# A change to a kernel

A Trainium2 kernel in raw Bass. Each change is traced through the code before it is run; then its result is given, and at the end why.

## The inputs

From the reference program:

~~~python
D_MODEL = 1024
BATCH = 1
SEQ = 256
DEPTH = 2
CHUNK = 64
LOOKBACK_CHUNKS = 8
BAND = (LOOKBACK_CHUNKS + 1) * CHUNK
N_MIXERS = 2
N_HEADS = 16
HEAD_DIM = D_MODEL // N_HEADS
MAX_REL = 128
N_REL = 2 * MAX_REL + 1
SSM_GROUP = 16
SSM_GROUPS = D_MODEL // SSM_GROUP
SSM_STATE = 64
DT_MIN = 1e-3
DT_MAX = 1e-1
N_EXPERT_GROUPS = 4
EXPERTS_PER_GROUP = 8
N_EXPERTS = N_EXPERT_GROUPS * EXPERTS_PER_GROUP
TOP_K = 2
D_EXPERT = D_MODEL // 4
RMS_EPS = 1e-6
NEG_BIG = -1e30
kernel_name = "interleaved_chunkattn_s5_hiermoe"
_drawn_inputs = setup_inputs
def setup_inputs(seed: int = 0) -> dict:
    key = jax.random.key(seed)
    ks = jax.random.split(key, 24)
    n_attn = (DEPTH + 1) // 2
    n_ssm = DEPTH // 2
    D, F = D_MODEL, D_EXPERT
    nrm = jax.random.normal
    f32 = jnp.float32
    log_step = jax.random.uniform(ks[5], (n_ssm, SSM_GROUPS), f32,
                                  float(np.log(DT_MIN)), float(np.log(DT_MAX)))
    lam_im_base = jnp.pi * jnp.arange(SSM_STATE, dtype=f32)
    return {
        "x": nrm(ks[0], (BATCH, SEQ, D), f32),
        "norm_mix": 1.0 + 0.02 * nrm(ks[1], (DEPTH, D), f32),
        "norm_ffn": 1.0 + 0.02 * nrm(ks[2], (DEPTH, D), f32),
        "norm_final": 1.0 + 0.02 * nrm(ks[3], (D,), f32),
        "attn_w_qkv": nrm(ks[4], (n_attn, D, 3 * D), f32) * D ** -0.5,
        "attn_w_o": nrm(ks[6], (n_attn, D, D), f32) * D ** -0.5,
        "attn_rel_bias": 0.1 * nrm(ks[7], (n_attn, N_HEADS, N_REL), f32),
        "ssm_lambda_re": -0.5 + 0.01 * nrm(ks[8], (n_ssm, SSM_GROUPS, SSM_STATE), f32),
        "ssm_lambda_im": lam_im_base + 0.01 * nrm(ks[9], (n_ssm, SSM_GROUPS, SSM_STATE), f32),
        "ssm_log_step": log_step,
        "ssm_b_re": nrm(ks[10], (n_ssm, SSM_GROUPS, SSM_STATE, SSM_GROUP), f32) * (2 * SSM_GROUP) ** -0.5,
        "ssm_b_im": nrm(ks[11], (n_ssm, SSM_GROUPS, SSM_STATE, SSM_GROUP), f32) * (2 * SSM_GROUP) ** -0.5,
        "ssm_c_re": nrm(ks[12], (n_ssm, SSM_GROUPS, SSM_GROUP, SSM_STATE), f32) * SSM_STATE ** -0.5,
        "ssm_c_im": nrm(ks[13], (n_ssm, SSM_GROUPS, SSM_GROUP, SSM_STATE), f32) * SSM_STATE ** -0.5,
        "ssm_d": nrm(ks[14], (n_ssm, D), f32),
        "ssm_w_out": nrm(ks[15], (n_ssm, D, 2 * D), f32) * D ** -0.5,
        "moe_w_group_router": nrm(ks[16], (DEPTH, D, N_EXPERT_GROUPS), f32) * D ** -0.5,
        "moe_b_group_router": 0.01 * nrm(ks[17], (DEPTH, N_EXPERT_GROUPS), f32),
        "moe_w_expert_router": nrm(ks[18], (DEPTH, N_EXPERT_GROUPS, D, EXPERTS_PER_GROUP), f32) * D ** -0.5,
        "moe_b_expert_router": 0.01 * nrm(ks[19], (DEPTH, N_EXPERT_GROUPS, EXPERTS_PER_GROUP), f32),
        "moe_w_gate": nrm(ks[20], (DEPTH, N_EXPERTS, D, F), f32) * D ** -0.5,
        "moe_w_up": nrm(ks[21], (DEPTH, N_EXPERTS, D, F), f32) * D ** -0.5,
        "moe_w_down": nrm(ks[22], (DEPTH, N_EXPERTS, F, D), f32) * F ** -0.5,
    }
def setup_inputs(seed=0):
    import zlib
    import numpy as np
    out = dict(_drawn_inputs(seed))
    spreads = {}
    factors = {}
    for name, (base, spread) in spreads.items():
        noise = np.random.default_rng([zlib.crc32(name.encode()), seed]).standard_normal(out[name].shape)
        drawn = base * np.exp(spread * noise) if base else spread * noise
        out[name] = __import__('jax').numpy.asarray(drawn.astype(out[name].dtype))
    for name, factor in factors.items():
        out[name] = (out[name] * factor).astype(out[name].dtype)
    return out
~~~

## The kernel

This version passes the check below. Parts that the changes do not touch are left out, as marked.

~~~python
from contextlib import ExitStack
import numpy as np
import concourse.bass as bass
from concourse import mybir
F32 = mybir.dt.float32
F32R = mybir.dt.float32r
I32 = mybir.dt.int32
ALU = mybir.AluOpType
ACT = mybir.ActivationFunctionType
AX = mybir.AxisListType
P = 128
D = 1024
T = 256
TT = T // P
KT = D // P
H, HD = 16, 64
HP = H // 2
CH = 64
MAXREL = 128
NREL = 2 * MAXREL + 1
G, GC, NS = 64, 16, 64
ST = G * NS // P
NCH = T // CH
EG, EPG = 4, 8
E = EG * EPG
F = D // 4
FT = F // P
CAP = 64
WINDOWS = T // CAP
QUAD = 4
QS = QUAD * CAP
NQ = E // QUAD
NR = EG + E
EPS = 1e-6
NEG = -1e30
RING = 4
SLOT = 3 * D * F // P
REV = 2 * T - 1 - P
WCOL = D // RING
HPS = WCOL // P
UNITS = 6
GU = 2 * D * F // P
WARM = {"start": 6, "norm": 7, "choice": 5, "ranks": 2, "state-space norm": 8, "last loads": 3}
TURNS = (2, 4)
def trunk_program(nc, a, out):
    ctx = ExitStack()
    with ctx:
        base = (nc.sbuf_base + 63) // 64 * 64
        where = [base]
        def fixed(name, shape, dt=F32):
            n = int(np.prod(shape[1:])) * 4
            t = nc.alloc_sbuf_tensor_at(name, shape, dt, offset=where[0])
            where[0] += (n + 63) // 64 * 64
            return t
        def sem(name):
            return ctx.enter_context(nc.semaphore(name))
# ... lines 57 to 68 left out
        before = fixed("before", [P, P])
# ... lines 70 to 86 left out
        def at(name, shape, off, dt=F32):
            return nc.alloc_sbuf_tensor_at(name, shape, dt, offset=arena + 4 * off)
        qk = at("qk", [P, 2, 4, T], 0)
        v = at("v", [P, 2, TT, WCOL], 2048)
        oT = at("oT", [P, KT, T], 3072)
# ... lines 92 to 126 left out
        def down_banks(r):
            return slice(2, 4) if r else slice(6, 8)
        def glu_bank(u):
            return (6, 7, 0, 1, 2, 3, 6, 7)[u]
        ps = ctx.enter_context(nc.psum_tensor("ps", [P, 8, 512], F32))
        rev_dram = nc.dram_tensor("rev_bias", (H, REV), F32).ap()
# ... lines 133 to 149 left out
        s_done, nmax_ready, exp_done, p_ready, pt_done, pt_evac_a = (
            sem(n) for n in ("s_done", "nmax_ready", "exp_done", "p_ready", "pt_done", "pt_evac_a"))
        o_done, o_evac = sem("o_done"), sem("o_evac")
        proj_done, proj_added = sem("proj_done"), sem("proj_added")
# ... lines 154 to 190 left out
        def full_before(layer):
            return 48 + 16 + layer * (NQ * 32 + 32)
# ... lines 193 to 195 left out
            def __init__(self, eng, s, start=0):
                self.eng, self.s, self.start, self.n = eng, s, start, 0
            def __call__(self, ins):
                self.n += 1
                ins.then_inc(self.s, 1)
                self.eng.wait_ge(self.s, self.start + self.n)
        @block.sync
        def _(sp):
# ... lines 204 to 207 left out
            def load_qkv(s):
                for i in range(3):
                    sp.dma_start(ring[:, s, :].rearrange("p (i k n) -> p i k n", i=3, k=KT)[:, i],
                                 wqkv[:, :, i * D + s * WCOL:i * D + (s + 1) * WCOL]).then_inc(slot_full[s], 16)
            load_qkv(0)
            sp.wait_ge(rev_stored, 16)
# ... lines 214 to 244 left out
            def gate_up(layer, e, s, full):
                for i, w in enumerate((wg, wu)):
                    src = w[:, bass.ds(E * layer + e, 1), :].rearrange("p o n -> p (o n)")
                    sp.dma_start(ring[:, s, i * n_mat:(i + 1) * n_mat], src).then_inc(full[s], 16)
            def down(layer, e, s, full):
                src = wd[:, bass.ds(E * layer + e, 1), :].rearrange("p o n -> p (o n)")
                sp.dma_start(ring[:, s, GU:SLOT], src).then_inc(full[s], 16)
            def experts(layer):
                S = main[layer]
# ... lines 254 to 265 left out
                R = more[layer]
# ... lines 267 to 276 left out
            for s in range(RING):
                sp.wait_ge(slot_free[s], 1)
                sp.dma_start(ring[:, s, 0:KT * WCOL].rearrange("p (k n) -> p k n", k=KT),
                             wo[:, :, s * WCOL:(s + 1) * WCOL]).then_inc(slot_full[s], 16)
                down(0, s, s, down_full)
            experts(0)
# ... lines 283 to 297 left out
        def _(pool):
            pc = Chain(pool, pool_chain)
            def load_normw(i):
                pool.wait_ge(xn_ready, 2 * i)
                pool.dma_start(normw[:], norms[i].rearrange("(o d) -> o d", o=1).to_broadcast([P, D]))\
                    .then_inc(normw_loaded, 16)
            G_ = nc.gpsimd
            def discretise():
# ... lines 306 to 309 left out
                def by_group(ap):
                    return ap.rearrange("s (g p) -> s g p", g=2)
# ... lines 312 to 317 left out
                MAGIC = float(1.5 * 2 ** 23)
# ... lines 319 to 327 left out
                PI = float(np.nextafter(np.float32(np.pi), np.float32(0)))
                pc(G_.tensor_scalar(d[:, 6, :], ang, -PI, PI, ALU.max, ALU.min))
                pc(G_.tensor_scalar(t2, d[:, 6, :], 0.0, -2.0, ALU.min, ALU.mult))
                pc(G_.tensor_tensor(t1, d[:, 6, :], t2, ALU.add))
                G_.tensor_scalar(d[:, 7, :], t1, -1.0, float(np.pi / 2), ALU.mult, ALU.add).then_inc(ang_ready, 1)
                pool.wait_ge(ang_sin, 1)
                pool.wait_ge(step_exp, 2)
# ... lines 335 to 340 left out
                pc(G_.tensor_tensor(t2, li, li, ALU.mult))
                G_.tensor_tensor(den, t1, t2, ALU.add).then_inc(den_ready, 1)
                pool.wait_ge(inv_ready, 1)
                pc(G_.tensor_tensor(t1, nre, lr, ALU.mult))
# ... lines 345 to 429 left out
            for o in range(KT):
                pool.wait_ge(z_ready, o + 1)
                def by_tile(ap):
                    return ap.rearrange("p (k j t) -> p j k t", k=NCH, t=CH)
# ... lines 434 to 448 left out
                pool.wait_ge(q4_ready, o + 1)
                nc.gpsimd.tensor_tensor(q1, q1, q4[:], ALU.add).then_inc(q_ready, 1)
            pool.wait_ge(bu_used, 2 * KT)
            pool.wait_ge(z_ready, KT)
# ... lines 453 to 455 left out
        def _(act):
# ... lines 457 to 461 left out
            def norm_root(i):
                act.wait_ge(ms_ready, i + 1)
                nc.scalar.activation(small[:, 2, :], small[:, 1, :], ACT.Sqrt).then_inc(rms_ready, 1)
            def turn_evac(i):
                for g in range(4):
                    act.wait_ge(tr_done, 4 * i + g + 1)
                    tt, half = divmod(g, 2)
                    nc.scalar.copy(xnT[:, 4 * half:4 * half + 4, tt * P:(tt + 1) * P],
                                   ps[:, g % 2, :].rearrange("p (k t) -> p k t", k=4))\
                      .then_inc(tr_evac, 1)
            norm_root(0)
            turn_evac(0)
            def evac_qkv(u):
                s, c = divmod(u, UNITS)
                act.wait_ge(qkv_done, u + 1)
                src = ps[:, u % 3, 0:WCOL]
                dst = qk[:, s % 2, c, :] if c < 4 else v[:, s % 2, c - 4, :]
                if c < HPS:
                    dst = dst.rearrange("p (t q) -> p t q", t=TT)
                    src = src.rearrange("p (t q) -> p t q", t=TT)[:, :, ::-1]
                nc.scalar.copy(dst, src).then_inc(qkv_evac, 1)
            def exps(hp):
                act.wait_ge(nmax_ready, hp + 1)
                for h in range(2):
                    for qt in range(2):
                        w = slice(0, P) if qt == 0 else slice(P, 3 * P)
                        sl = s_sb[:, hp % 2, h, w]
                        nc.scalar.activation(sl, sl, ACT.Exp, bias=stat[:, 0, hp % 2, h, qt:qt + 1],
                                             accum_out=stat[:, 1, hp % 2, h, qt:qt + 1]).then_inc(exp_done, 1)
            def evac_pT(hp):
                act.wait_ge(pt_done, hp + 1)
                nc.scalar.copy(pT[:], ps[:, 5:7, 0:3 * P]).then_inc(pt_evac_a, 1)
            def evac_o(hp):
                act.wait_ge(o_done, hp + 1)
                nc.scalar.copy(oT[:, hp, :].rearrange("p (t q) -> p t q", t=TT),
                               ps[:, 7, 0:T].rearrange("p (t q) -> p t q", t=TT)[:, :, ::-1]).then_inc(o_evac, 1)
# ... lines 498 to 517 left out
            def take_gathered(S, n, us):
                for u in us:
                    act.wait_ge(S.gath_done, 4 * n + u + 1)
                    nc.scalar.copy(xg[:, 2 * u:2 * u + 2, :], ps[:, u % 2, :].rearrange("p (c s) -> p c s", c=2))\
                      .then_inc(S.xg_evac, 1)
            def take_turned(S, n):
                act.wait_ge(S.turn_done, n + 1)
                nc.scalar.copy(pickT[:], ps[:, 5, :].rearrange("p (r t) -> p r t", r=2)).then_inc(S.pt_evac, 1)
# ... lines 526 to 544 left out
            def moe_start(S, n):
                take_gathered(S, n, range(4))
                take_turned(S, n)
            def layer_moe(layer):
                i = 2 * layer + 1
                norm_root(i)
                turn_evac(i)
                for tt in range(TT):
                    act.wait_ge(xn_ready, 2 * i + tt + 1)
                    nc.scalar.copy(xh[:, tt, :], xn[:, tt, :]).then_inc(xh_ready, 1)
                act.wait_ge(logit_done, layer + 1)
                nc.scalar.copy(logT[0:NR, :], ps[0:NR, 2, 0:T]).then_inc(logit_evac, 1)
                act.wait_ge(glog_ready, layer + 1)
                nc.scalar.activation(gexp[:], gexp[:], ACT.Exp).then_inc(gexp_done, 1)
                act.wait_ge(e2_ready, layer + 1)
                nc.scalar.activation(small[:, 9, :], small[:, 8, :], ACT.Exp).then_inc(e2_done, 1)
                moe_start(main[layer], 0)
                with act.Fori(0, NQ - 1) as it:
                    moe_act(main[layer], it, False)
                moe_act(main[layer], NQ - 1, True)
                act.wait_ge(count_ready, layer + 1)
                most = act.value_load(count_i[0:1, layer:layer + 1], min_val=0, max_val=T)
                with act.If(most > CAP):
                    with act.Fori(0, WINDOWS - 1) as w:
                        moe_start(more[layer], w * NQ)
                        with act.Fori(0, NQ - 1) as it:
                            moe_act(more[layer], w * NQ + it, False)
                        moe_act(more[layer], w * NQ + NQ - 1, True)
                act.nop()
# ... lines 574 to 576 left out
            def gelu(o):
                act.wait_ge(gelu_in, o + 1)
                nc.scalar.activation(yT[:, o, :], yb[:, o % 2, :], ACT.Gelu_apprx_tanh).then_inc(gelu_done, 1)
            def gate(u):
                act.wait_ge(glu_done, u + 1)
                if u >= 2:
                    act.wait_ge(glu_added, u - 1)
                nc.scalar.activation(sig[:, u % 2, :], ps[:, glu_bank(u), WCOL:2 * WCOL], ACT.Sigmoid).then_inc(sig_done, 1)
            for o in range(KT):
                gelu(o)
            for u in range(2 * RING):
                gate(u)
            layer_moe(1)
            norm_root(4)
        @block.vector
        def _(dve):
            lk = Chain(dve, dve_chain)
            V = nc.vector
            def norm(i):
                ss, ms, rt, r0, t0, t1, rs = (small[:, j, :] for j in (0, 1, 2, 3, 4, 5, 6))
                for tt in range(TT):
                    lk(V.tensor_tensor_reduce(out=xn[:, tt, :], in0=x[:, tt, :], in1=x[:, tt, :], scale=1.0, scalar=0.0,
                                              op0=ALU.mult, op1=ALU.add, accum_out=ss[:, tt:tt + 1]))
                V.tensor_scalar(ms, ss, 1.0 / D, EPS, ALU.mult, ALU.add).then_inc(ms_ready, 1)
                dve.wait_ge(rms_ready, i + 1)
                lk(V.reciprocal(r0, rt))
                lk(V.tensor_tensor(t0, r0, r0, ALU.mult))
                lk(V.tensor_tensor(t1, t0, ms, ALU.mult))
                lk(V.tensor_scalar(t0, t1, -0.5, 1.5, ALU.mult, ALU.add))
                lk(V.tensor_tensor(rs, r0, t0, ALU.mult))
                if i:
                    dve.wait_ge(normw_loaded, 16 * i)
                else:
                    dve.wait_ge(normw0_loaded, 16)
                for tt in range(TT):
# ... lines 612 to 617 left out
            dve.wait_ge(x_loaded, 16)
            norm(0)
            dve.wait_ge(bias_loaded, 32)
            for col in (P - CH, 3 * P - CH):
                lk(V.memset(bias[P - CH:P, :, col:col + CH], NEG))
            def att_norm(hp):
                b = hp % 2
                dve.wait_ge(exp_done, 4 * hp + 4)
                lk(V.reciprocal(stat[:, 2, b], stat[:, 1, b]))
                for qt, w in ((0, slice(0, P)), (1, slice(P, 3 * P))):
                    n = w.stop - w.start
                    V.tensor_tensor(s_sb[:, b, :, w], s_sb[:, b, :, w],
                                    stat[:, 2, b, :, qt:qt + 1].to_broadcast([P, 2, n]), ALU.mult).then_inc(p_ready, 1)
            def att_max(hp):
                b = hp % 2
                dve.wait_ge(s_done, hp + 1)
                if hp >= 2:
                    dve.wait_ge(pt_done, hp - 1)
                lk(V.scalar_tensor_tensor(out=s_sb[:, b], in0=ps[:, 3:5, 0:3 * P], scalar=HD ** -0.5,
                                          in1=bias[:, 2 * hp:2 * hp + 2, :], op0=ALU.mult, op1=ALU.add))
                lk(V.tensor_reduce(stat[:, 0, b, :, 0:1], s_sb[:, b, :, 0:P], AX.X, ALU.max, negate=True))
                V.tensor_reduce(stat[:, 0, b, :, 1:2], s_sb[:, b, :, P:3 * P], AX.X, ALU.max, negate=True)\
                 .then_inc(nmax_ready, 1)
            for hp in range(0, HP, HPS):
                att_max(hp)
                att_max(hp + 1)
                att_norm(hp)
                att_norm(hp + 1)
            for u in range(2 * RING):
                s, tt = divmod(u, 2)
                dve.wait_ge(proj_done, u + 1)
                xs = x[:, tt, s * WCOL:(s + 1) * WCOL]
                V.tensor_tensor(xs, xs, ps[:, u % 3, 0:WCOL], ALU.add).then_inc(proj_added, 1)
            dve.wait_ge(proj_added, 2 * RING)
            dve.wait_ge(den_ready, 1)
            V.reciprocal(disc[:, 0, :], disc[:, 5, :]).then_inc(inv_ready, 1)
            def routing(layer):
                def bc(ap, n):
                    return ap.unsqueeze(2).to_broadcast([P, TT, n])
                r0, r1, r2, r3, r4, r5 = (route[:, j] for j in range(6))
                v0, v1, v2, v3 = (small[:, j, :] for j in (7, 8, 9, 10))
                m1 = small[:, 11, :]
                gl, el = glog[:, :, 0:EG], glog[:, :, EG:]
                for tt in range(TT):
                    dve.wait_ge(xh_ready, 2 * layer + tt + 1)
                    V.tensor_tensor(xl[:, tt, :], xn[:, tt, :], xh[:, tt, :].bitcast(F32), ALU.subtract).then_inc(xl_ready, 1)
                dve.wait_ge(logits_turned, layer + 1)
                lk(V.tensor_tensor(glog[:], ps[:, 4, 0:TT * NR].rearrange("p (t n) -> p t n", t=TT),
                                   router_b[:, layer].unsqueeze(1).to_broadcast([P, TT, NR]), ALU.add))
                lk(V.tensor_reduce(v0.unsqueeze(2), gl, AX.X, ALU.max))
                V.tensor_tensor(gexp[:], gl, bc(v0, EG), ALU.subtract).then_inc(glog_ready, 1)
                lk(V.tensor_tensor(r2[:, :, 0:EG], gl, bc(v0, EG), ALU.is_equal))
                lk(V.tensor_tensor(r3[:, :, 0:EG], r2[:, :, 0:EG], rev_g[:].unsqueeze(1).to_broadcast([P, TT, EG]), ALU.mult))
                lk(V.tensor_reduce(v1.unsqueeze(2), r3[:, :, 0:EG], AX.X, ALU.max))
                lk(V.tensor_tensor(r2[:, :, 0:EG], rev_g[:].unsqueeze(1).to_broadcast([P, TT, EG]), bc(v1, EG), ALU.is_equal))
                lk(V.tensor_scalar(r3[:, :, 0:EG], r2[:, :, 0:EG], 3e38, NEG, ALU.mult, ALU.add))
                lk(V.tensor_tensor(r4.rearrange("p t (g e) -> p t g e", g=EG), el.rearrange("p t (g e) -> p t g e", g=EG),
                                   r3[:, :, 0:EG].unsqueeze(3).to_broadcast([P, TT, EG, EPG]), ALU.min))
                reve = rev_e[:].unsqueeze(1).to_broadcast([P, TT, E])
                def first_max(src, top, hot):
                    lk(V.tensor_reduce(top.unsqueeze(2), src, AX.X, ALU.max))
                    lk(V.tensor_tensor(r3, src, bc(top, E), ALU.is_equal))
                    lk(V.tensor_tensor(r1, r3, reve, ALU.mult))
                    lk(V.tensor_reduce(v0.unsqueeze(2), r1, AX.X, ALU.max))
                    lk(V.tensor_tensor(hot, reve, bc(v0, E), ALU.is_equal))
                first_max(r4, m1, r5)
                lk(V.scalar_tensor_tensor(out=r0, in0=r5, scalar=2.0 * NEG, in1=r4, op0=ALU.mult, op1=ALU.add))
                first_max(r0, v2, r2)
                V.tensor_tensor(v1, v2, m1, ALU.subtract).then_inc(e2_ready, 1)
                V.tensor_tensor(sel[:], r5, r2, ALU.add).then_inc(sel_ready, 1)
                dve.wait_ge(gexp_done, layer + 1)
                lk(V.tensor_reduce(v3.unsqueeze(2), gexp[:], AX.X, ALU.add))
                lk(V.reciprocal(v3, v3))
                dve.wait_ge(e2_done, layer + 1)
                lk(V.tensor_scalar(v0, v2, 1.0, None, ALU.add))
                lk(V.reciprocal(m1, v0))
                lk(V.tensor_tensor(v0, m1, v3, ALU.mult))
                lk(V.tensor_tensor(v1, v0, v2, ALU.mult))
                lk(V.tensor_tensor(r0, r5, bc(v0, E), ALU.mult))
                lk(V.tensor_tensor(r1, r2, bc(v1, E), ALU.mult))
                lk(V.tensor_tensor(gates[:], r0, r1, ALU.add))
                dve.wait_ge(rank_done, layer + 1)
                lk(V.scalar_tensor_tensor(out=r1, in0=ps[:, 3, 0:TT * E].rearrange("p (t e) -> p t e", t=TT), scalar=1.0,
                                          in1=sel[:], op0=ALU.add, op1=ALU.mult))
                lk(V.tensor_scalar(rank[:], r1, -1.0, None, ALU.add))
                lk(V.tensor_reduce(r0[:, 0, 0:1], ps[:, 3, TT * E:(TT + 1) * E], AX.X, ALU.max))
                V.tensor_copy(count_i[:, layer:layer + 1], r0[:, 0, 0:1]).then_inc(count_ready, 1)
                dve.wait_ge(count_ready, layer + 1)
            def make_pick(S, n, it):
                V.tensor_copy(gq[:], gates[:, :, bass.ds(QUAD * it, QUAD)]).then_inc(S.pick_ready, 1)
                for tt in range(TT):
                    rk = rank[:, tt, bass.ds(QUAD * it, QUAD)].unsqueeze(2).to_broadcast([P, QUAD, CAP])
                    V.tensor_tensor(pick[:, tt], slot_iota[:].unsqueeze(1).to_broadcast([P, QUAD, CAP]), rk,
                                    ALU.is_equal).then_inc(S.pick_ready, 1)
            def take_gslot(S, n):
                dve.wait_ge(S.turn_done, n + 1)
                for h in range(2):
                    part = slice(CAP * h, CAP * (h + 1))
                    V.tensor_copy(gslot[part, :], ps[part, 4, 256 + h:256 + h + 7:6]).then_inc(S.gslot_ready, 1)
            def moe_start(S, n, it, w=None):
                if w is None:
                    dve.sem_inc(S.x_added, 4)
                make_pick(S, n, it)
                take_gslot(S, n)
            def moe_dve(S, n, it, last):
# ... lines 723 to 737 left out
                for u in range(4):
                    tt, h = divmod(u, 2)
                    dve.wait_ge(S.comb_done, 4 * n + u + 1)
                    xs = x[:, tt, 512 * h:512 * (h + 1)]
                    V.tensor_tensor(xs, xs, ps[:, (0, 1, 6, 7)[u], :], ALU.add).then_inc(S.x_added, 1)
                dve.wait_ge(S.x_added, 4 * n + 8)
            def take_constants():
# ... lines 745 to 758 left out
            def layer_moe(layer):
                i = 2 * layer + 1
                norm(i)
                routing(layer)
                S = main[layer]
                moe_start(S, 0, 0)
                if layer == 0:
                    with dve.Fori(0, TURNS[0]) as it:
                        moe_dve(S, it, it, False)
                    take_constants()
                    with dve.Fori(TURNS[0], TURNS[1]) as it:
                        moe_dve(S, it, it, False)
                    dve.wait_ge(b_turned, 1)
                    V.tensor_copy(bT[:], ps[:, 0:4, :].rearrange("p (r h) (i q) -> p r (h i) q", r=2, q=P))\
                     .then_inc(bT_evac, 1)
                    with dve.Fori(TURNS[1], NQ - 1) as it:
                        moe_dve(S, it, it, False)
                else:
                    with dve.Fori(0, NQ - 1) as it:
                        moe_dve(S, it, it, False)
                moe_dve(S, NQ - 1, NQ - 1, True)
                most = dve.value_load(count_i[0:1, layer:layer + 1], min_val=0, max_val=T)
                with dve.If(most > CAP):
                    dve.sem_inc(more[layer].x_added, 4)
                    with dve.Fori(0, WINDOWS - 1) as w:
                        V.tensor_scalar(rank[:], rank[:], float(CAP), None, ALU.subtract)\
                         .then_inc(more[layer].window, 1)
                        dve.wait_ge(more[layer].window, w + 1)
                        moe_start(more[layer], w * NQ, 0, w)
                        with dve.Fori(0, NQ - 1) as it:
                            moe_dve(more[layer], w * NQ + it, it, False)
                        moe_dve(more[layer], w * NQ + NQ - 1, NQ - 1, True)
                dve.nop()
# ... lines 792 to 803 left out
            def by_tile(ap):
                return ap.rearrange("p (k j t) -> p j k t", k=NCH, t=CH)
            def fourth(o):
                if o:
                    dve.wait_ge(q_ready, 2 * o)
                si = sinT[:, 4 * o:4 * o + 4, :].unsqueeze(2).to_broadcast([P, 4, NCH, CH])
                early = slice(0, NCH // 2)
                V.tensor_tensor(by_tile(q4[:])[:, :, early], by_tile(zb[:, o % 2, 0, :])[:, :, early], si[:, :, early],
                                ALU.mult).then_inc(q4_ready, 1)
                dve.wait_ge(q4_ready, o + 1)
            def step(o):
                mine = slice(4 * o, 4 * o + 4)
                zr, zi = zb[:, o % 2, 0, :], zb[:, o % 2, 1, :]
                if o >= 2:
                    dve.wait_ge(q_ready, 2 * (o - 1))
                for h in range(2):
                    dve.wait_ge(bu_done, 2 * o + h + 1)
                    bre, bim = (ps[:, 2 * h:2 * h + 2, T * r:T * (r + 1)].rearrange("p j (k t) -> p j k t", t=CH)
                                for r in range(2))
                    two = slice(4 * o + 2 * h, 4 * o + 2 * h + 2)
                    co, si = (t[:, two, :].unsqueeze(2).to_broadcast([P, 2, NCH, CH]) for t in (cosT, sinT))
                    zrh, zih = (by_tile(part)[:, 2 * h:2 * h + 2] for part in (zr, zi))
                    ta, tc = (tmp[:, 2 * T * i:2 * T * (i + 1)].rearrange("p (j k t) -> p j k t", j=2, t=CH) for i in range(2))
                    V.tensor_tensor(zrh, bre, co, ALU.mult)
                    V.tensor_tensor(ta, bim, si, ALU.mult)
                    V.tensor_tensor(zih, bim, co, ALU.mult)
                    V.tensor_tensor(tc, bre, si, ALU.mult).then_inc(bu_used, 1)
                    dve.wait_ge(bu_used, 2 * o + h + 1)
                    V.tensor_tensor(zrh, zrh, ta, ALU.add)
                    lk(V.tensor_tensor(zih, zih, tc, ALU.subtract))
                if o:
                    fourth(o - 1)
                if o >= 2:
                    finish(o - 2)
                dq = decayT[:, mine, :].rearrange("p j t -> p (j t)")
                z = zb[:, o % 2].rearrange("p r (k j t) -> p r k j t", k=NCH, t=CH)
                n = 4 * CH
                for k in range(NCH):
                    for r, part in enumerate((zr, zi)):
                        part = part[:, n * k:n * (k + 1)]
                        ins = V.tensor_tensor_scan(part, dq, part, 0.0, ALU.mult, ALU.add)
                        ins.then_inc(z_ready if (k == NCH - 1 and r) else dve_chain, 1)
                        if not (k == NCH - 1 and r):
                            lk.n += 1
                    if k < NCH - 1:
                        dve.wait_ge(dve_chain, lk.n)
                        last, swapped, head = z[:, :, k, :, CH - 1], z[:, ::-1, k, :, CH - 1], z[:, :, k + 1, :, 0]
                        c1, c2 = sc[:, 10:12, 0:4], sc[:, 12:14, 0:4]
                        V.tensor_tensor(c1, last, wre[:, mine].unsqueeze(1).to_broadcast([P, 2, 4]), ALU.mult)
                        lk(V.tensor_tensor(c2, swapped, wsg[:, :, mine], ALU.mult))
                        lk(V.tensor_tensor(c1, c1, c2, ALU.add))
                        lk(V.tensor_tensor(head, head, c1, ALU.add))
            def finish(o):
                dve.wait_ge(y_done, o + 1)
                if o >= 2:
                    dve.wait_ge(gelu_done, o - 1)
                V.scalar_tensor_tensor(out=yb[:, o % 2, :], in0=xnT[:, o, :], scalar=dskip[:, o:o + 1],
                                       in1=ps[:, 4 + o % 2, 0:T], op0=ALU.mult, op1=ALU.add).then_inc(gelu_in, 1)
            def glu(u):
                s, tt = divmod(u, TT)
                dve.wait_ge(sig_done, u + 1)
                xs = x[:, tt, s * WCOL:(s + 1) * WCOL]
                lk(V.tensor_tensor(sig[:, u % 2, :], sig[:, u % 2, :], ps[:, glu_bank(u), 0:WCOL], ALU.mult))
                V.tensor_tensor(xs, xs, sig[:, u % 2, :], ALU.add).then_inc(glu_added, 1)
            for o in range(KT):
                step(o)
# ... lines 870 to 873 left out
            for u in range(2 * RING):
                glu(u)
            dve.wait_ge(glu_added, 2 * RING)
            layer_moe(1)
            norm(4)
        @block.tensor
        def _(pe):
            mm = nc.tensor.matmul
            def turn(i):
                for g in range(4):
                    tt, half = divmod(g, 2)
                    pe.wait_ge(xn_ready, 2 * i + tt + 1)
                    if g >= 2:
                        pe.wait_ge(tr_evac, 4 * i + g - 1)
                    for k in range(4):
                        kt = 4 * half + k
                        ins = nc.tensor.transpose(ps[:, g % 2, k * P:(k + 1) * P],
                                                  xn[:, tt, kt * P:(kt + 1) * P], ident[:])
                    ins.then_inc(tr_done, 1)
                pe.wait_ge(tr_evac, 4 * i + 4)
            def keep_warm(bank, n):
                for _ in range(n):
                    mm(ps[:, bank, :], ones[:], ident[:].unsqueeze(1).to_broadcast([P, 4, P]), start=True, stop=True)
            pe.wait_ge(const_ready, 7)
            keep_warm(7, WARM["start"])
            turn(0)
            def qkv(u):
# ... lines 901 to 905 left out
                w = ring[:, s, :].rearrange("p (i k n) -> p i k n", i=3, k=KT)
                for kt in range(KT):
                    if c < 4:
                        ins = mm(ps[:, u % 3, 0:T], w[:, c // HPS, kt, (c % HPS) * P:(c % HPS + 1) * P], xnT[:, kt, :],
                                 start=(kt == 0), stop=(kt == KT - 1))
                    else:
                        ins = mm(ps[:, u % 3, 0:WCOL], xnT[:, kt, (c - 4) * P:(c - 3) * P], w[:, 2, kt, :],
                                 start=(kt == 0), stop=(kt == KT - 1))
                ins.then_inc(qkv_done, 1)
                if c == UNITS - 1:
                    pe.wait_ge(qkv_done, u + 1)
                    pe.sem_inc(slot_free[s], 1)
            def scores(hp):
                if hp:
                    pe.wait_ge(nmax_ready, hp)
                pe.wait_ge(qkv_evac, UNITS * (hp // HPS) + 4)
                for h in range(2):
                    rows = slice(HD * h, HD * (h + 1))
                    par_s, pair = (hp // HPS) % 2, hp % HPS
                    q, kk = qk[rows, par_s, pair, :], qk[rows, par_s, HPS + pair, :]
                    mm(ps[:, 3 + h, 0:P], q[:, 0:P], kk[:, 0:P], start=True, stop=True)
                    ins = mm(ps[:, 3 + h, P:3 * P], q[:, P:T], kk[:, 0:T], start=True, stop=True)
                ins.then_inc(s_done, 1)
            def turn_p(hp):
                pe.wait_ge(p_ready, 2 * hp + 2)
                if hp:
                    pe.wait_ge(pt_evac_a, hp)
                for h in range(2):
                    for j in range(3):
                        ins = nc.tensor.transpose(ps[:, 5 + h, j * P:(j + 1) * P],
                                                  s_sb[:, hp % 2, h, j * P:(j + 1) * P], ident[:])
                ins.then_inc(pt_done, 1)
            def mix(hp):
                pe.wait_ge(qkv_evac, UNITS * (hp // HPS) + UNITS)
                pe.wait_ge(pt_evac_a, hp + 1)
                if hp:
                    pe.wait_ge(o_evac, hp)
                for h in range(2):
                    rows = slice(HD * h, HD * (h + 1))
                    vv = v[:, (hp // HPS) % 2]
                    cols = slice(HD * (2 * (hp % HPS) + h), HD * (2 * (hp % HPS) + h + 1))
                    mm(ps[rows, 7, 0:P], vv[:, 0, cols], pT[:, h, 0:P], start=True, stop=True)
                    mm(ps[rows, 7, P:T], vv[:, 0, cols], pT[:, h, P:2 * P], start=True, stop=False)
                    ins = mm(ps[rows, 7, P:T], vv[:, 1, cols], pT[:, h, 2 * P:3 * P], start=False, stop=True)
                ins.then_inc(o_done, 1)
            def project(u, kts):
                s, tt = divmod(u, TT)
                if kts[0] == 0:
                    pe.wait_ge(slot_full[s], 64)
                    if u < 3:
                        pe.wait_ge(qkv_evac, UNITS * RING)
                        pe.wait_ge(o_evac, 3)
                    else:
                        pe.wait_ge(proj_added, u - 2)
                elif kts[0] == 3:
                    pe.wait_ge(o_evac, 6)
                w = ring[:, s, 0:KT * WCOL].rearrange("p (k n) -> p k n", k=KT)
                for kt in kts:
                    ins = mm(ps[:, u % 3, 0:WCOL], oT[:, kt, tt * P:(tt + 1) * P], w[:, kt, :],
                             start=(kt == 0), stop=(kt == KT - 1))
                if kts[-1] == KT - 1:
                    ins.then_inc(proj_done, 1)
                    if tt == 1:
                        pe.wait_ge(proj_done, u + 1)
                        pe.sem_inc(slot_free[s], 1)
            for u in range(UNITS - 1):
                qkv(u)
            scores(0)
            qkv(UNITS - 1)
            for s in range(1, RING + 1):
                u, hp = UNITS * s, HPS * (s - 1)
                steps = [(qkv, u), (qkv, u + 1), (scores, hp + 1), (qkv, u + 2), (turn_p, hp),
                         (qkv, u + 3), (mix, hp), (qkv, u + 4), (turn_p, hp + 1), (scores, hp + 2),
                         (qkv, u + 5), (mix, hp + 1)]
                for step, arg in steps:
                    if step is qkv and s == RING:
                        part, unit_o = divmod(arg - u, 3)
                        project(unit_o, range(3 * part, 3 * part + 3))
                    elif step is not scores or arg < HP:
                        step(arg)
            pe.wait_ge(o_evac, HP)
            for u in range(2 * RING):
                project(u, range(6 if u < 3 else 0, KT))
            def router(layer):
                pe.wait_ge(small_loaded, 16 * 18)
                for kt in range(KT):
                    ins = mm(ps[0:NR, 2, 0:T], router_w[:, layer, kt, :], xnT[:, kt, :], start=(kt == 0), stop=(kt == KT - 1))
                ins.then_inc(logit_done, 1)
                pe.wait_ge(logit_evac, layer + 1)
                for tt in range(TT):
                    ins = nc.tensor.transpose(ps[:, 4, tt * NR:(tt + 1) * NR], logT[0:NR, tt * P:(tt + 1) * P],
                                              ident[0:NR, 0:NR])
                ins.then_inc(logits_turned, 1)
                keep_warm(5, WARM["choice"])
                pe.wait_ge(sel_ready, layer + 1)
                mm(ps[:, 3, 0:E], before[:], sel[:, 0, :], start=True, stop=True)
                mm(ps[:, 3, E:2 * E], before[:], sel[:, 1, :], start=True, stop=False)
                mm(ps[:, 3, E:2 * E], ones[:], sel[:, 0, :], start=False, stop=True)
                mm(ps[:, 3, 2 * E:3 * E], ones[:], sel[:, 0, :], start=True, stop=False)
                mm(ps[:, 3, 2 * E:3 * E], ones[:], sel[:, 1, :], start=False, stop=True).then_inc(rank_done, 1)
                keep_warm(5, WARM["ranks"])
            def gather(S, n, us):
                xs = [t[:].rearrange("p t (q c) -> p t q c", c=KT) for t in (xh, xl)]
                for u in us:
                    if u >= 2:
                        pe.wait_ge(S.xg_evac, 4 * n + u - 1)
                    for c in range(2):
                        for i in range(2 * TT):
                            part, tt = divmod(i, TT)
                            ins = mm(ps[:, u % 2, c * QS:(c + 1) * QS], xs[part][:, tt, :, 2 * u + c],
                                     pick[:, tt].rearrange("p e s -> p (e s)"), start=(i == 0), stop=(i == 2 * TT - 1))
                    ins.then_inc(S.gath_done, 1)
            def turn_pick(S, n):
                for r in range(2):
                    for tt in range(TT):
                        nc.tensor.transpose(ps[:, 5, (2 * r + tt) * P:(2 * r + tt + 1) * P],
                                            pick[:, tt, 2 * r:2 * r + 2].rearrange("p e s -> p (e s)").bitcast(F32), ident[:])
                for r in range(2):
                    for tt in range(TT):
                        ins = mm(ps[:, 4, 256 + QUAD * r:256 + QUAD * (r + 1)],
                                 pick[:, tt, 2 * r:2 * r + 2].rearrange("p e s -> p (e s)").bitcast(F32), gq[:, tt, :],
                                 start=(tt == 0), stop=(tt == TT - 1))
                ins.then_inc(S.turn_done, 1)
            def moe_start(S, n):
                pe.wait_ge(S.pick_ready, 3 * n + 3)
                pe.wait_ge(S.x_added, 4 * n + 4)
                gather(S, n, range(4))
                turn_pick(S, n)
            def moe_pe(S, n, start, dstart, per, dper, last):
                pe.wait_ge(S.xg_evac, 4 * n + 4)
                pe.wait_ge(S.gslot_ready, 2 * n + 2)
                for r in range(2):
                    for h in range(2):
                        pe.wait_ge(S.full[2 * r + h], start + per * (n + 1))
                    for c in range(KT):
                        for h in range(2):
                            s = 2 * r + h
                            w = ring[:, s, 0:GU].rearrange("p (u c f) -> p u c f", u=2, c=KT)[:, :, c, :]
                            ins = mm(ps[CAP * h:CAP * (h + 1), 2 + r, :], xg[:, c, CAP * s:CAP * (s + 1)], w,
                                     start=(c == 0), stop=(c == KT - 1))
                    ins.then_inc(S.gu_done, 1)
                    if last and r == 0:
                        keep_warm(4, WARM["last loads"])
                def turn_hidden(r):
                    pe.wait_ge(S.hid_ready, 2 * n + r + 1)
                    for j in range(FT):
                        ins = nc.tensor.transpose(ps[:, 4 + r, j * P:(j + 1) * P], hid[:, r, j:F:FT], ident[:])
                    ins.then_inc(S.hT_done, 1)
                def down_product(r):
                    pe.wait_ge(S.hT_evac, 2 * n + r + 1)
                    for h in range(2):
                        pe.wait_ge(S.dfull[2 * r + h], dstart + dper * (n + 1))
                    for j in range(FT):
                        for b in range(2):
                            for h in range(2):
                                s = 2 * r + h
                                w = ring[:, s, GU:SLOT].rearrange("p (j d) -> p j d", j=FT)[:, j, 512 * b:512 * (b + 1)]
                                ins = mm(ps[CAP * h:CAP * (h + 1), down_banks(r).start + b, :], hidT[:, r, j, CAP * h:CAP * (h + 1)], w,
                                         start=(j == 0), stop=(j == FT - 1))
                    ins.then_inc(S.down_done, 1)
                def combine(us, parts):
                    for u in us:
                        tt, b = divmod(u, 2)
                        for i in parts:
                            r, y = i // 2, (yh, yl)[i % 2]
                            ins = mm(ps[:, (0, 1, 6, 7)[u], :], pickT[:, r, tt * P:(tt + 1) * P],
                                     y[:, r, 512 * b:512 * (b + 1)], start=(i == 0), stop=(i == 3))
                        if parts[-1] == 3:
                            ins.then_inc(S.comb_done, 1)
# ... lines 1075 to 1093 left out
                pe.wait_ge(S.yl_done, 2 * n + 2)
                combine((0, 1), (3,))
                combine((2, 3), (0, 1, 2, 3))
            def banks_free(n):
                S = main[0]
                pe.wait_ge(S.x_added, 4 * n + 4)
                pe.wait_ge(S.xg_evac, 4 * n + 4)
            def turn_constants():
                banks_free(TURNS[0])
                pe.wait_ge(craw_loaded, 64)
                for r in range(2):
                    for i in range(KT):
                        ins = nc.tensor.transpose(ps[:, 2 * r + i // 4, (i % 4) * P:(i % 4 + 1) * P],
                                                  c_raw[:, r, i].rearrange("p u n -> p (u n)"), ident[:])
                ins.then_inc(c_turned, 1)
                pe.wait_ge(par_ready, 1)
                for j, src in enumerate((4, 1, 2, 9, 8)):
                    ins = nc.tensor.transpose(ps[:, 6, j * ST:(j + 1) * ST], disc[:, src, :], ident[0:ST, 0:ST])
                ins.then_inc(par_turned, 1)
                pe.wait_ge(par_evac, 1)
            def turn_inputs():
                banks_free(TURNS[1])
                pe.wait_ge(b_ready, 1)
                for r in range(2):
                    for i in range(KT):
                        ins = nc.tensor.transpose(ps[:, 2 * r + i // 4, (i % 4) * P:(i % 4 + 1) * P],
                                                  b_blk[:, r, 4 * i:4 * i + 4].rearrange("p s c -> p (s c)"), ident[:])
                ins.then_inc(b_turned, 1)
                pe.wait_ge(bT_evac, 1)
            def layer_moe(layer):
                keep_warm(5, WARM["norm"])
                turn(2 * layer + 1)
                router(layer)
                pe.wait_ge(xl_ready, 2 * layer + 2)
                def one_pass(n, last):
                    moe_pe(main[layer], n, full_before(layer), 16 * NQ * layer, 32, 16, last)
                moe_start(main[layer], 0)
                if layer == 0:
                    with pe.Fori(0, TURNS[0]) as it:
                        one_pass(it, False)
                    turn_constants()
                    with pe.Fori(TURNS[0], TURNS[1]) as it:
                        one_pass(it, False)
                    turn_inputs()
                    with pe.Fori(TURNS[1], NQ - 1) as it:
                        one_pass(it, False)
                else:
                    with pe.Fori(0, NQ - 1) as it:
                        one_pass(it, False)
                one_pass(NQ - 1, True)
                pe.wait_ge(count_ready, layer + 1)
                most = pe.value_load(count_i[0:1, layer:layer + 1], min_val=0, max_val=T)
                with pe.If(most > CAP):
                    pe.sem_inc(more[layer].ring_passed, 1)
                    def one_more(n, last):
                        moe_pe(more[layer], n, 0, 0, 192, 192, last)
                        pe.wait_ge(more[layer].down_done, 2 * n + 2)
                        pe.sem_inc(more[layer].ring_passed, 1)
                    with pe.Fori(0, WINDOWS - 1) as w:
                        moe_start(more[layer], w * NQ)
                        with pe.Fori(0, NQ - 1) as it:
                            one_more(w * NQ + it, False)
                        one_more(w * NQ + NQ - 1, True)
                pe.nop()
            layer_moe(0)
            keep_warm(5, WARM["state-space norm"])
            turn(2)
            def inputs(o, h):
                if o:
                    pe.wait_ge(bu_used, 2 * (o - 1) + h + 1)
                for r in range(2):
                    for j in range(2 * h, 2 * h + 2):
                        rows = slice(32 * j, 32 * (j + 1))
                        ins = mm(ps[:, j, T * r:T * (r + 1)], bT[rows, r, o, :], xnT[rows, o, :],
                                 start=True, stop=True, tile_position=(32 * j, 0))
                ins.then_inc(bu_done, 1)
            def outputs(o, r):
                pe.wait_ge(q_ready, 2 * o + r + 1)
                if r == 0 and o >= 2:
                    pe.wait_ge(gelu_in, o - 1)
                for j in range(4):
                    rows = slice(32 * j, 32 * (j + 1))
                    ins = mm(ps[rows, 4 + o % 2, 0:T], cT[:, r, 4 * o + j, :],
                             qb[:, r, :].rearrange("p (k j t) -> p k j t", k=NCH, t=CH)[:, :, j, :],
                             start=(r == 0), stop=(r == 1), tile_position=(0, 32 * j))
# ... lines 1179 to 1182 left out
            def unit(u, kts):
                s, tt = divmod(u, TT)
                if kts[0] == 0:
                    pe.wait_ge(slot_full[s], full_before(1))
                    if 2 <= u < 6:
                        pe.wait_ge(bu_used, 2 * KT)
                    elif u >= 6:
                        pe.wait_ge(glu_added, u - 5)
                pe.wait_ge(gelu_done, kts[-1] + 1)
# ... lines 1192 to 1224 left out
_INS = ["x", "norm_mix", "norm_ffn", "norm_final", "attn_w_qkv", "attn_w_o", "attn_rel_bias", "ssm_lambda_re",
# ... lines 1226 to 1228 left out
def kernel(**inputs):
# ... lines 1230 to 1233 left out
    for name in _INS:
        arr = np.ascontiguousarray(inputs[name])
        arrays[f"in_{name}"] = arr
        aps[name] = nc.dram_tensor(f"in_{name}", arr.shape, mybir.dt.from_np(arr.dtype), kind="ExternalInput").ap()
    out = nc.dram_tensor("out_0", (1, T, D), F32, kind="ExternalOutput").ap()
# ... lines 1239 to 1242 left out
~~~

## The check

Each version is built for the chip and then run in the instruction-level simulator with its race detector on. The run must end, and the outputs must be finite and agree with the reference within bounds. A version can fail by a data race, a semaphore race, a deadlock, NaN or inf, wrong values, a read of memory that it has not written, or a refusal by the build. The simulator fills memory that was never written with NaN and refuses most reads of bytes that still belong to an earlier tile.

## Change 1, to the kernel above

~~~diff
--- before.py
+++ after.py
@@ -647,7 +647,7 @@
                 s, tt = divmod(u, 2)
                 dve.wait_ge(proj_done, u + 1)
                 xs = x[:, tt, s * WCOL:(s + 1) * WCOL]
-                V.tensor_tensor(xs, xs, ps[:, u % 3, 0:WCOL], ALU.add).then_inc(proj_added, 1)
+                V.tensor_tensor(xs, xs, ps[:, u % 7, 0:WCOL], ALU.add).then_inc(proj_added, 1)
             dve.wait_ge(proj_added, 2 * RING)
             dve.wait_ge(den_ready, 1)
             V.reciprocal(disc[:, 0, :], disc[:, 5, :]).then_inc(inv_ready, 1)
@@ -955,13 +955,17 @@
                     if u < 3:
                         pe.wait_ge(qkv_evac, UNITS * RING)
                         pe.wait_ge(o_evac, 3)
+                    elif u < 5:
+                        pe.wait_ge(nmax_ready, HP)
+                    elif u < 7:
+                        pe.wait_ge(pt_evac_a, HP)
                     else:
-                        pe.wait_ge(proj_added, u - 2)
+                        pe.wait_ge(proj_added, 1)
                 elif kts[0] == 3:
                     pe.wait_ge(o_evac, 6)
                 w = ring[:, s, 0:KT * WCOL].rearrange("p (k n) -> p k n", k=KT)
                 for kt in kts:
-                    ins = mm(ps[:, u % 3, 0:WCOL], oT[:, kt, tt * P:(tt + 1) * P], w[:, kt, :],
+                    ins = mm(ps[:, u % 7, 0:WCOL], oT[:, kt, tt * P:(tt + 1) * P], w[:, kt, :],
                              start=(kt == 0), stop=(kt == KT - 1))
                 if kts[-1] == KT - 1:
                     ins.then_inc(proj_done, 1)
@@ -982,10 +986,12 @@
                         part, unit_o = divmod(arg - u, 3)
                         project(unit_o, range(3 * part, 3 * part + 3))
                     elif step is not scores or arg < HP:
+                        if s == RING and arg == HP - 1 and step in (turn_p, mix):
+                            project(3 if step is turn_p else 4, range(6))
                         step(arg)
             pe.wait_ge(o_evac, HP)
             for u in range(2 * RING):
-                project(u, range(6 if u < 3 else 0, KT))
+                project(u, range(6 if u < 5 else 0, KT))
             def router(layer):
                 pe.wait_ge(small_loaded, 16 * 18)
                 for kt in range(KT):
@@ -1121,7 +1127,7 @@
                 ins.then_inc(b_turned, 1)
                 pe.wait_ge(bT_evac, 1)
             def layer_moe(layer):
-                keep_warm(5, WARM["norm"])
+                keep_warm((7, 5)[layer], WARM["norm"])
                 turn(2 * layer + 1)
                 router(layer)
                 pe.wait_ge(xl_ready, 2 * layer + 2)
~~~

### Trace

1. The diff in order.
 - DVE residual add: source bank changes from `u % 3` to `u % 7`.
 - `project`, waits: for `kts[0] == 0`, u=3,4 wait `nmax_ready` 8, u=5,6 wait `pt_evac_a` 8, and u=7 waits `proj_added` 1. These replace `proj_added` u-2.
 - `project`, output: bank `u % 7`.
 - Interleave at s == RING: `project(3, range(6))` goes before `turn_p(7)`, and `project(4, range(6))` before `mix(7)`.
 - Final loop: `range(6 if u < 5 else 0, KT)`.
 - `keep_warm` in `layer_moe`: bank 7 for layer 0, bank 5 for layer 1.

2. Bank map. Units 0..7 take banks 0,1,2,3,4,5,6,0 on both PE and DVE, since both sides use `u % 7`. The width is WCOL = 256 fp32, 1 KiB, inside one bank. Attention uses banks 3,4 for scores, 5,6 for turned probabilities and 7 for `mix`. The operands remain a matmul into PSUM and a DVE add with one PSUM input, both legal.

3. The PE order at s=4, with u=24 and hp=6, expands to: project(0,0..2), project(1,0..2), scores(7), project(2,0..2), turn_p(6), project(0,3..5), mix(6), project(1,3..5), **project(3,0..5)**, turn_p(7), scores(8) skipped, project(2,3..5), **project(4,0..5)**, mix(7). Does the inserted test fire elsewhere? `arg == HP - 1` also holds for scores(7), but `step in (turn_p, mix)` excludes it. The qkv entries take the first branch. So each insertion happens exactly once.

4. Unit 3 in bank 3. Last foreign reader: DVE `att_max(7)`, whose `in0=ps[:, 3:5, 0:3 * P]` goes through `lk`, followed by the reductions and `.then_inc(nmax_ready, 1)`. There is one increment per head pair, so value 8 means `att_max(7)` is done with banks 3 and 4. `pe.wait_ge(nmax_ready, HP)` stands before the first matmul. The last foreign writer is scores(7), on PE itself and earlier; the Trainium skill's PSUM page says matmuls complete in program order. Bank 3 is free.

5. Can that wait hang? `att_max(7)` needs `s_done` 8, from scores(7), issued before project(3). It also needs `pt_done` 6, from turn_p(5), issued at s=3. DVE must first finish `att_norm(4)`, `att_norm(5)` and `att_max(6)`. Their inputs are exps(4), exps(5) and scores(6), all behind PE work of s=3 or earlier. None needs turn_p(7) or mix(7). No cycle.

6. Does project(3,0..5) read oT tiles that are not written? The `elif kts[0] == 3` wait does not apply to it, because its kts[0] is 0. However project(0,3..5) ran earlier on PE with `pe.wait_ge(o_evac, 6)`, so tiles 0..5 are evacuated. `evac_o(6)` may be writing tile 6 meanwhile, which is disjoint. The same holds for project(4,0..5). Tiles 6 and 7 are read only after `pe.wait_ge(o_evac, HP)`.

7. Weights. Unit 3 uses slot 1 and unit 4 uses slot 2, each waiting `slot_full[s]` 64, that is 3*16 for qkv plus 16 for wo. SP issues the wo load of slot 2 after `slot_free[2]` reaches 1, which PE raises at the end of its sixth qkv unit, in s=2. SP's loop over s needs only slot_free 1 for slots 0..2, all raised before s=4. The printed lines give no dependence on later PE work.

8. Could a slot be released while an inserted half still needs it? `sem_inc(slot_free[s], 1)` fires only when `kts[-1] == KT - 1` and tt == 1. For slot 1 that is project(3,6..7) in the final loop, after unit 2; for slot 2 it is unit 5, after unit 4. The inserted calls end at kt 5 and neither increment `proj_done` nor release. `proj_done` counts 1..8 in unit order, which is what DVE's `proj_done, u + 1` expects. Down weights land at GU = 4096 and up, while wo occupies 0..2047.

9. Open accumulation groups. Unit 3 starts at kt=0 in bank 3, stays open through turn_p(7) (banks 5,6), project(2) (bank 2), project(4) (bank 4) and mix(7) (bank 7), then continues with kt 6,7 and start=False. Does any start=True hit bank 3 or 4 in between? A first matmul clears has_written over its whole bank on the quadrants it writes, but the banks listed are all different and scores(8) does not exist. Both partial sums survive. Units 0..2 keep their own banks as before.

10. Final loop: units 0..4 run kt 6,7, giving kts[0] = 6 and no wait inside; they need none beyond `o_evac` 8. Units 5 and 6 run all eight kt in banks 5 and 6. Foreign reader: `evac_pT(7)` copying `ps[:, 5:7, 0:3 * P]`, counted by `pt_evac_a` 8, which the new branch waits for. Its increment depends on turn_p(7), already issued. Closed, including the bank-collision rule.

11. Unit 7 reuses bank 0. Its wait is `proj_added` 1. DVE adds unit 0 first and is the only incrementer, and DVE is a strict FIFO with increments on completion, so value 1 means the read of unit 0's bank 0 is done. Later adds read banks 1..6. DVE needs only `proj_done` 1 for it, already issued. No ambiguity over which increment meets the wait, and no hang.

12. DVE adding unit u while PE writes units u+1 onwards: all banks differ until unit 7, covered above. DVE's `x` slices and the final `proj_added` 8 wait are unchanged.

13. Layer 0 `keep_warm(7, 7)` writes all 512 columns of bank 7. Its last reader is `evac_o(7)`, closed by PE's earlier `wait_ge(o_evac, HP)`. No projection unit lives in bank 7. Bank 5 may still hold unread unit 5 at this point, which the move avoids. The moved data is scratch; bank 7's next use in layer 0 is the combine, which begins with start=True.

14. After that, `turn(1)` writes banks 0 and 1. Is unit 7 in bank 0 read by then? PE waits `xn_ready` 3, produced in `norm(1)`, which DVE starts after `dve.wait_ge(proj_added, 2 * RING)`. So all eight banks' reads precede turn(1), and also router's banks 2 and 4, `keep_warm(5, ...)` and the rank matmuls in bank 3. The tail of norm is partly left out, but xn is written after that wait in DVE order.

15. Layer 1 still uses bank 5 for warming, as before. `keep_warm(5, WARM["state-space norm"])` is untouched and far from the projections.

16. Weighing: no fault was found. The riskiest new access is project(3) writing bank 3 while attention is still running; it is closed by `pe.wait_ge(nmax_ready, HP)`. Next is unit 7 onto bank 0, closed by `proj_added` 1. The sums keep their kt order within each group, so values should match. The expected outcome is a pass.

Verdict before the run: it passes the check (chance of passing: 94 in 100).

### Result

The version passed the check.

## Why change 1 passed

A near version failed with a data race:

~~~text
PsumBankConflict: PSUM bank conflict (core 0): PE WRITE(ps) and the earlier DVE READ(ps) both use PSUM bank 5, partitions 0-31, and nothing orders them: the earlier instruction is DVE instruction #70 and engine PE is only synchronized with DVE instructions through #65.
Prior Instruction I-1633 : DVE TensorTensor wait:S[proj_done]>=6 out=[dt.float32@x_50_set+1536:[[2048, 128], [1, 256]]] in=[dt.float32@x_50_set+1536:[[2048, 128], [1, 256]], dt.float32@ps_set+2560:[[4096, 128], [1, 256]]] op=AluOpType.add  update:S[proj_added]++1
[cut]
~~~

From that version to this one:

~~~diff
--- before.py
+++ after.py
@@ -1128,5 +1128,5 @@
                 pe.wait_ge(bT_evac, 1)
             def layer_moe(layer):
-                keep_warm(5, WARM["norm"])
+                keep_warm((7, 5)[layer], WARM["norm"])
                 turn(2 * layer + 1)
                 router(layer)
~~~

The easiest place to break is the warm-up of layer 0. The change puts unit 5 in bank 5, because both engines now use `u % 7`. After its last projection PE goes straight on to `keep_warm`. Of DVE's adds it has by then waited only through `pe.wait_ge(proj_added, 1)`, which proves that unit 0 was read and says nothing of unit 5.

The near version warmed bank 5 there. Its message names the pair: a PE write against DVE #70, the add with `S[proj_done]>=6`, reading `ps_set+2560`. That is 5 * 512, so bank 5 and unit 5. PE was synchronized only through #65, which fits the add of unit 0. The race detector's rule comes from the message: accesses of two engines to one bank and partition range must be ordered. The Trainium skill's PSUM page says the chip does not arbitrate such a meeting.

`keep_warm((7, 5)[layer], WARM["norm"])` moves the layer 0 writes to bank 7, which no projection uses. Its last reader, `evac_o(7)`, is covered by `pe.wait_ge(o_evac, HP)`.

The other new writes have waits too: `nmax_ready` 8 for banks 3 and 4, `pt_evac_a` 8 for banks 5 and 6, and `proj_added` 1 for unit 7 in bank 0. `turn(1)` follows `xn_ready`, which DVE raises after waiting for `proj_added` 8.

The trace in hindsight. The forecast was right. Step 13 decided it, with the very risk that the near version shows, though step 16 ranked the write to bank 3 as riskiest.
Step 10, "no wait inside", is false for units 1 and 3: with tt == 1 they wait for `proj_done` at `u + 1` after their matmuls. That is PE's own count, so it cannot hang.
Step 11, "Later adds read banks 1..6", is false: units 1 to 6 do, but unit 7's add reads bank 0.
Step 13, "bank 7's next use in layer 0 is the combine", is false: `down_product(0)` comes first, since `down_banks(0)` is `slice(6, 8)`. It also starts with `start=(j == 0)`, so nothing changes.
Step 14, "all eight banks' reads", is false: eight units use seven banks.
Steps 5 and 10 rest partly on the left-out ACT order, and step 14 on the left-out tail of `norm`. The pass settles these for the simulator only.

To carry over. When PSUM results are spread over more banks and the reuse waits are relaxed, check the next scratch writes by the same engine, such as warm-up matmuls, against reads of those banks that no wait yet covers.
